# A change to a kernel

A Trainium2 kernel in raw Bass. Each change is traced through the code before it is run; then its result is given, and at the end why.

## The inputs

From the reference program:

~~~python
D_MODEL = 1024
BATCH = 1
SEQ = 1024
DEPTH = 1
N_MIXERS = 3
RMS_EPS = 1e-6
BLOCK = 128
NEG = -1e30
SWA_HEAD_DIM = 64
SWA_HEADS = D_MODEL // SWA_HEAD_DIM
SWA_KV_HEADS = SWA_HEADS // 8
SWA_GROUP = SWA_HEADS // SWA_KV_HEADS
WINDOW = 128
SB_HEAD_DIM = 64
SB_HEADS = D_MODEL // SB_HEAD_DIM
RET_QK_DIM = 256
RET_HEADS = D_MODEL // RET_QK_DIM
RET_V_DIM = 2 * RET_QK_DIM
D_FF = 4 * D_MODEL
N_A = len(range(0, DEPTH, N_MIXERS))
N_B = len(range(1, DEPTH, N_MIXERS))
N_C = len(range(2, DEPTH, N_MIXERS))
GRID_W = 64
CTX_LEN = 256
MLA_HEADS = 8
QK_NOPE = 64
QK_ROPE = 32
QK_DIM = QK_NOPE + QK_ROPE
V_DIM = 64
Q_LORA = 384
KV_LORA = 256
ROPE_THETA = 10000.0
Q_BLOCK = 128
F_GROUPS = 4
F_GROUP_DIM = 128
D_F = F_GROUPS * F_GROUP_DIM
OFF_Q = 0
OFF_KV = OFF_Q + Q_LORA
OFF_KPE = OFF_KV + KV_LORA
OFF_F = OFF_KPE + QK_ROPE
OFF_GA = OFF_F + D_F
OFF_GB = OFF_GA + D_MODEL
N_IN = OFF_GB + D_MODEL
N_EXPERTS = 16
D_EXPERT = 512
CAPACITY_FACTOR = 2
EPS = 1e-6
def setup_inputs(seed=0):
    out = dict(first_inputs(seed))
    for name, value in second_inputs(seed + 1).items():
        if name != "x":
            out[name + "_2"] = value
    return out
def setup_inputs(seed=0):
    import zlib
    import numpy as np
    out = dict(_drawn_inputs(seed))
    spreads = {}
    factors = {'attn_norm': 5.4,
     'mlp_norm': 3.021,
     'final_norm': 2.885,
     'swa_sinks': 2.858,
     'ctx_2': 8.0,
     'c_ctx_2': 8.0,
     'b_mod_2': 4.457,
     'norm1_g_2': 8.0,
     'q_a_norm_g_2': 8.0,
     'kv_a_norm_g_2': 8.0,
     'w_q_up_2': 4.603,
     'q_norm_g_2': 8.0,
     'k_norm_g_2': 8.0,
     'norm2_g_2': 8.0}
    for name, (base, spread) in spreads.items():
        noise = np.random.default_rng([zlib.crc32(name.encode()), seed]).standard_normal(out[name].shape)
        drawn = base * np.exp(spread * noise) if base else spread * noise
        out[name] = __import__('jax').numpy.asarray(drawn.astype(out[name].dtype))
    for name, factor in factors.items():
        out[name] = (out[name] * factor).astype(out[name].dtype)
    return out
~~~

## The kernel

This version passes the check below. Parts that the changes do not touch are left out, as marked.

~~~python
from contextlib import ExitStack
import numpy as np
import concourse.bass as bass
from concourse import mybir
F32 = mybir.dt.float32
F32R = mybir.dt.float32r
U32 = mybir.dt.uint32
ALU = mybir.AluOpType
ACT = mybir.ActivationFunctionType
AX = mybir.AxisListType
P = 128
T = 1024
# ... lines 13 to 15 left out
KB = 1024
MLA_SCALE = 96.0 ** -0.5
O_CONST = 0
O_RING = 7 * KB
N_RAW, N_HL = 3, 4
O_HL = O_RING + N_RAW * 4 * KB
O_X = O_HL + N_HL * 8 * KB
# ... lines 23 to 28 left out
    def wait_ge(self, sem, value):
        if self.met.get(id(sem), 0) < value:
            self.met[id(sem)] = value
            self.e.wait_ge(sem, value)
class Steps:
    def __init__(self, sem):
        self.sem, self.value, self.taken = sem, {}, 0
    def plan(self, *steps):
        for s in steps:
            assert s not in self.value, s
            self.value[s] = len(self.value) + 1
# ... lines 40 to 43 left out
    def one(self, *step):
        self.taken += 1
        assert self.value[step] == self.taken, (step, self.value[step], self.taken)
        return self.sem, 1
class Loads:
    def __init__(self, sem):
        self.sem = sem
    def at(self, n):
        return self.sem, 16 * n
class Stage:
    def __init__(self, sem, name, pool=True):
        self.pe, self.act, self.dve = (Steps(sem(f"{name}_{e}")) for e in ("products", "act", "dve"))
        self.pool = Steps(sem(f"{name}_pool")) if pool else None
# ... lines 57 to 60 left out
def f(ap):
    return ap.bitcast(F32)
# ... lines 63 to 66 left out
def _program(nc, A, out, ctx):
    def sem(name):
        return ctx.enter_context(nc.semaphore(name))
    base = (nc.sbuf_base + 31) // 32 * 32
    ctx.enter_context(nc.sbuf_tensor("arena", [P, ARENA // 4], F32))
    psum = ctx.enter_context(nc.psum_tensor("psum", [P, 8, 512], F32))
    def at(name, shape, off, dt=F32):
        return nc.alloc_sbuf_tensor_at(name, [P] + list(shape), dt, offset=base + off)
    def pair(name, shape, off_hi, off_lo):
        return at(name + "_hi", shape, off_hi, F32R), at(name + "_lo", shape, off_lo, F32R)
    def bank(b, lo=0, hi=512):
        return psum[:, b, lo:hi]
    def two(b, c0=0, c1=1024):
        return psum[:, b:b + 2, :].rearrange("p b n -> p (b n)")[:, c0:c1]
    def half(i):
        return slice(512 * i, 512 * i + 512)
    ident = at("ident", [128], O_CONST)
    ones = at("ones", [128], O_CONST + 512)
    vec = at("vec", [128], O_CONST + 1024)
    mod = at("mod", [64], O_CONST + 1536)
    gq = at("gq", [32], O_CONST + 2048)
    gk = at("gk", [32], O_CONST + 2048 + 128)
    rope = at("rope", [8, 64], O_CONST + 3072)
# ... lines 90 to 92 left out
    G1, G2, GF = vec[:, 0:8], vec[:, 8:16], vec[:, 16:24]
    N1, N2 = vec[:, 24:32], vec[:, 32:40]
    GQA, GKVA = vec[:, 40:43], vec[:, 43:45]
    BMOD = vec[:, 48:96]
    SINK = vec[:, 96:112]
    EPSV = vec[:, 112:113]
# ... lines 99 to 105 stand in the diff
        return v.unsqueeze(2).to_broadcast([P, n, P])
    turn = [0]
    def next_banks(n=1, but=()):
        b = turn[0]
        while b + n > 8 or set(but) & set(range(b, b + n)):
            b = (b + 1) % 8
        turn[0] = (b + n) % 8
        return b
# ... lines 114 to 118 left out
    def hand_over(b, n, *marks):
        for i in range(b, b + n):
            emptied[i] = marks
    class Tile:
        def __init__(self, name, i, width, done):
            self.name, self.i, self.width, self.done, self.side = name, i, width, done, 0
    tiles = []
    w_raw = [at(f"raw{i}", [1024], O_RING + i * 4 * KB) for i in range(N_RAW)]
    w_in = [Loads(sem(f"raw_in{i}")) for i in range(N_RAW)]
    w_hl = [pair(f"w{i}", [1024], O_HL + i * 8 * KB, O_HL + i * 8 * KB + 4 * KB) for i in range(N_HL)]
    w_raw_free = [None] * N_RAW
    w_hi, w_lo = sem("w_hi_made"), sem("w_lo_made")
    def tile(name, i, done, width=1024):
        tiles.append(Tile(name, i, width, done))
        return len(tiles) - 1
    def place_tiles(ring, first_ring, few, n_few):
# ... lines 135 to 141 stand in the diff
            slot_last[x.slot], place_last[x.place] = t, t
    def load_tile(sp, t):
        x = tiles[t]
        if x.raw_before is not None:
            sp.wait_ge(w_lo, x.raw_before + 1)
        for mark in (w_raw_free[x.slot] or ()) if x.load == 1 else ():
            sp.wait_ge(*mark)
        sp.e.dma_start(w_raw[x.slot][:, 0:x.width], A[x.name][x.i]).then_inc(w_in[x.slot].sem, 16)
# ... lines 150 to 152 left out
        src, (hi, lo) = w_raw[x.slot][:, 0:x.width], w_hl[x.place]
# ... lines 154 to 157 left out
    def make_hi(act, upto):
        while made["hi"] <= min(upto, len(tiles) - 1):
            x = tiles[made["hi"]]
            act.wait_ge(*w_in[x.slot].at(x.load))
            if x.place_before is not None:
                act.wait_ge(*tiles[x.place_before].done)
            for mark in resume_at.get(made["hi"], ()):
                act.wait_ge(*mark)
            src, hi, _ = parts_of(x)
            act.e.activation(hi, src, ACT.Copy).then_inc(w_hi, 1)
            made["hi"] += 1
    def make_lo(dve, upto):
        while made["lo"] <= min(upto, len(tiles) - 1):
            x = tiles[made["lo"]]
            dve.wait_ge(w_hi, made["lo"] + 1)
            src, hi, lo = parts_of(x)
            dve.e.tensor_tensor(lo, src, f(hi), ALU.subtract).then_inc(w_lo, 1)
            made["lo"] += 1
# ... lines 176 to 180 left out
    def ch(t, k, c0=0, c1=1024):
        return t[0][:, k, c0:c1], t[1][:, k, c0:c1]
    class Norm:
        def __init__(self, name, sg, n, sq, inv, width=T, slot=0, but=(), scale=None, col=0):
# ... lines 185 to 190 left out
        def plan_banks(self, but=()):
            self.b = next_banks(self.banks, but)
        def buf(self, k):
            return self.sq[1 + k % (len(self.sq) - 1) if k else 0][:, 0:self.w]
        def square(self, act, k, x, *marks):
            for mark in marks:
                act.wait_ge(*mark)
            before = k - (len(self.sq) - 1)
            if before > 0:
                act.wait_ge(*self.s.dve(self.name, "add", before))
            scale = 1.0 if self.scale is None else self.scale[:, k:k + 1]
            act.e.activation(self.buf(k), x, ACT.Square, scale=scale).then_inc(*self.s.act.one(self.name, "sq", k))
        def add(self, dve, k):
            dve.wait_ge(*self.s.act(self.name, "sq", k))
            if k > 1:
                dve.wait_ge(*self.s.dve(self.name, "add", k - 1))
            dve.e.tensor_tensor(self.buf(0), self.buf(0), self.buf(k), ALU.add).then_inc(
                *self.s.dve.one(self.name, "add", k))
        def sums(self, pe):
            claim(pe, self.b_sum)
            last = (self.s.dve(self.name, "add", self.n - 1) if self.n > 1 else self.s.act(self.name, "sq", 0))
            pe.wait_ge(*last)
            for tb in range(self.nb):
                m = pe.e.matmul(psum[:, self.b_sum, tb:tb + 1], self.sq[0][:, tb * P:(tb + 1) * P], self.inv,
                                start=tb == 0, stop=tb == self.nb - 1, skip_group_check=True)
            m.then_inc(*self.s.pe.one(self.name, "sum"))
            hand_over(self.b_sum, 1, self.s.act(self.name, "sd"))
# ... lines 218 to 223 left out
        def diag(self, dve, dg, *marks):
            r = st[:, self.slot + 1, self.col]
            dve.wait_ge(*self.s.act(self.name, "sd"))
            dve.e.reciprocal(r, st[:, self.slot, self.col]).then_inc(*self.s.dve.one(self.name, "rs"))
            dve.wait_ge(*self.s.dve(self.name, "rs"))
            for mark in marks:
                dve.wait_ge(*mark)
            dve.e.tensor_tensor(dg[:, 0:self.nb, :], ident_rows(self.nb), by_block(r, self.nb),
                                ALU.mult).then_inc(*self.s.dve.one(self.name, "dg"))
        def rows(self, pe, dg):
            claim(pe, self.b, self.banks)
            pe.wait_ge(*self.s.dve(self.name, "dg"))
            for i in range(self.banks):
                w = min(4, self.nb - 4 * i)
                m = pe.e.matmul(psum[:, self.b + i, 0:w * P], ones[:],
                                dg[:, 4 * i:4 * i + w, :].rearrange("p a b -> p (a b)"), start=True, stop=True)
            m.then_inc(*self.s.pe.one(self.name, "row"))
# ... lines 241 to 250 left out
    class Apply:
        def __init__(self, name, nm, gain, src, dst, n=8, shift=None):
# ... lines 253 to 264 left out
        def done(self, k):
            return (self.nm.s.pool if self.of_pool(k) else self.nm.s.dve)(self.name, "lo", k)
        def tmp(self, k):
            return tmp[k % 2][:, 0:self.nm.w]
        def on_dve(self, dve, x_marks, *marks):
            s = self.nm.s
            dve.wait_ge(*s.pe(self.nm.name, "row"))
            for mark in marks:
                dve.wait_ge(*mark)
            for k in range(self.n + 1):
                if k < self.n:
                    for mark in x_marks(k):
                        dve.wait_ge(*mark)
                    if k > 1:
                        dve.wait_ge(*self.done(k - 2))
                    dve.e.scalar_tensor_tensor(self.tmp(k), self.src(k), self.gain[:, k:k + 1], self.nm.row(),
                                               ALU.mult, ALU.mult).then_inc(*s.dve.one(self.name, "t", k))
                if k and not self.of_pool(k - 1):
                    self.lo(dve, k - 1).then_inc(*s.dve.one(self.name, "lo", k - 1))
# ... lines 284 to 289 left out
        def on_act(self, act, *marks):
            s = self.nm.s
            for mark in marks:
                act.wait_ge(*mark)
            for k in range(self.n):
                act.wait_ge(*s.dve(self.name, "t", k))
                hi = self.dst(k)[0]
                if self.shift is None:
                    m = act.e.activation(hi, self.tmp(k), ACT.Copy)
                else:
                    m = act.e.activation(hi, self.tmp(k), ACT.Identity, bias=self.shift[:, k:k + 1])
                m.then_inc(*s.act.one(self.name, "hi", k))
        def on_pool(self, pool):
            for k in range(self.n):
                if self.of_pool(k):
                    self.lo(pool, k).then_inc(*self.nm.s.pool.one(self.name, "lo", k))
    class NormH(Norm):
        def __init__(self, name, sg, n, sq, inv, warm=None, **other):
            super().__init__(name, sg, n, sq, inv, **other)
            self.b_sums, self.warm_at = (self.b_sum, next_banks(1, other.get("but", ()))), warm
        def plan_square(self, k):
            self.s.act.plan(*([(self.name, "sq", k)] if k < self.n - 1 else [(self.name, "sq", k, i) for i in range(2)]))
        def plan_add(self, k):
            if k:
                self.s.dve.plan(*([(self.name, "add", k)] if k < self.n - 1 else
                                  [(self.name, "add", k, i) for i in range(2)]))
# ... lines 316 to 321 left out
        def square_half(self, act, i, x, *marks):
# ... lines 323 to 325 left out
            if i == 0:
                act.wait_ge(*self.s.dve(self.name, "add", k - len(self.sq) + 1))
            scale = 1.0 if self.scale is None else self.scale[:, k:k + 1]
            act.e.activation(self.buf(k)[:, half(i)], x[:, half(i)], ACT.Square, scale=scale).then_inc(
                *self.s.act.one(self.name, "sq", k, i))
        def add_half(self, dve, i):
            k = self.n - 1
            dve.wait_ge(*self.s.act(self.name, "sq", k, i))
# ... lines 334 to 336 left out
        def sums(self, pe, i):
            claim(pe, self.b_sums[i])
            pe.wait_ge(*self.s.dve(self.name, "add", self.n - 1, i))
            for tb in range(4):
                m = pe.e.matmul(psum[:, self.b_sums[i], tb:tb + 1], self.sq[0][:, (4 * i + tb) * P:(4 * i + tb + 1) * P],
                                self.inv, start=tb == 0, stop=tb == 3, skip_group_check=True)
            m.then_inc(*self.s.pe.one(self.name, "sum", i))
            hand_over(self.b_sums[i], 1, self.s.act(self.name, "sd", i))
# ... lines 345 to 348 left out
        def diag(self, dve, dg, i):
            r = st[:, self.slot + 1, 4 * i:4 * i + 4]
            dve.wait_ge(*self.s.act(self.name, "sd", i))
            dve.e.reciprocal(r, st[:, self.slot, 4 * i:4 * i + 4]).then_inc(*self.s.dve.one(self.name, "rs", i))
            dve.wait_ge(*self.s.dve(self.name, "rs", i))
            dve.e.tensor_tensor(dg[:, 4 * i:4 * i + 4, :], ident_rows(4), by_block(r, 4), ALU.mult).then_inc(
                *self.s.dve.one(self.name, "dg", i))
        def rows(self, pe, dg):
            claim(pe, self.b, 2)
            for i in range(2):
                pe.wait_ge(*self.s.dve(self.name, "dg", i))
                pe.e.matmul(bank(self.b + i), ones[:], dg[:, 4 * i:4 * i + 4, :].rearrange("p a b -> p (a b)"),
                            start=True, stop=True).then_inc(*self.s.pe.one(self.name, "row", i))
    class ApplyH(Apply):
# ... lines 363 to 375 left out
        def done(self, k, i=1):
            return self.nm.s.dve(self.name, "lo", 0, i) if k == 0 else super().done(k)
        def on_dve(self, dve, dg, x_marks):
# ... lines 379 to 386 left out
            def lo0(i):
                hi, lo = (x[:, half(i)] for x in self.dst(0))
                dve.wait_ge(*s.act(self.name, "hi", 0, i))
                dve.e.tensor_tensor(lo, self.tmp(0)[:, half(i)], f(hi), ALU.subtract).then_inc(
# ... lines 391 to 395 left out
            for k in range(1, 9):
                if k < 8:
                    for mark in x_marks(k):
                        dve.wait_ge(*mark)
                    if k > 1:
                        dve.wait_ge(*self.done(k - 2))
# ... lines 402 to 407 left out
        def on_act(self, act, *marks):
            s = self.nm.s
            for mark in marks:
                act.wait_ge(*mark)
            for i in range(2):
                act.wait_ge(*s.dve(self.name, "t", 0, i))
                act.e.activation(self.dst(0)[0][:, half(i)], self.tmp(0)[:, half(i)], ACT.Copy).then_inc(
                    *s.act.one(self.name, "hi", 0, i))
            for k in range(1, 8):
# ... lines 417 to 485 stand in the diff
                mk.then_inc(*si.pe.one("k"))
            for i in range(2):
                mv = mm3(pe.e, bank(kv_b[2 + i]), cols(wv, k, 128), ch(U, k, 512 * i, 512 * i + 512), k == 0, k == 7)
# ... lines 489 to 498 stand in the diff
    RB = at("RB", [1024], O_HL + 24 * KB)
    r_wide = at("r_wide", [8, P], O_HL + 28 * KB)
# ... lines 501 to 508 stand in the diff
    sw = Stage(sem, "swa")
    def mx(j, n, h):
        return small[:, 16 * (j % 2) + 2 * n + h:16 * (j % 2) + 2 * n + h + 1]
    def nm_(j, n, h):
        return small[:, 32 + 16 * (j % 2) + 2 * n + h:32 + 16 * (j % 2) + 2 * n + h + 1]
    def ssum(j):
        return small[:, 64 + 16 * (j % 2):80 + 16 * (j % 2)]
    def rows_of(h):
# ... lines 517 to 526 stand in the diff
            now, nxt, far = 0 <= j < 8, j + 1 < 8, j + 2 < 8
            if now:
                sw.pe.plan(("turn", j, s))
            if s and now:
# ... lines 531 to 533 left out
            if s in (2, 3) and now:
                sw.pe.plan(("row", j, s - 2))
            if s % 2 == 0 and nxt:
# ... lines 537 to 547 left out
            if s in (2, 3) and now:
                sw.act.plan(("row", j, s - 2))
            if s == 6 and now:
                sw.act.plan(("split", j, 0))
            if s == 0 and now and nxt:
                sw.act.plan(("q", j + 1, 1, 0), ("q", j + 1, 1, 1))
            if s == 4 and far:
# ... lines 555 to 560 stand in the diff
                sw.dve.plan(("q", j + 2, 0, 0), ("q", j + 2, 0, 1))
            if now:
                sw.dve.plan(("turn", j, s))
            if s % 2 == 0 and nxt:
                sw.dve.plan(*[("max", j + 1, n, h) for n in (s, s + 1) for h in range(2)], ("minus", j + 1, s // 2))
            if s == 6 and nxt:
                sw.dve.plan(("sink", j + 1))
            if s == 0 and now:
# ... lines 569 to 572 left out
                sw.dve.plan(("split", j - 1, 1))
            if s == 5 and now:
                sw.dve.plan(("out", j, 0))
            if s == 7 and now:
# ... lines 577 to 582 stand in the diff
        if j < 6:
            return Oraw[:, half(i)], Ohi[:, half(i)], Olo[:, half(i)]
        return O1raw[:, j, half(i)], O1[0][:, j, half(i)], O1[1][:, j, half(i)]
    def v_blocks(i, x):
        src = bank(B_T[i]).rearrange("p (n h d) -> p n h d", n=4, h=2)
        return src, vz[x][:, 4 * i:4 * i + 4, :].rearrange("p n (a d) -> p n a d", d=64)[:, :, 0:3:2, :]
    def turned(j, kb, ap):
# ... lines 590 to 596 stand in the diff
            pool.e.tensor_tensor(kst[1][1][rows_of(1 - z), :], R[0][rows_of(1), :], f(kst[1][0][rows_of(1), :]),
                                 ALU.subtract).then_inc(*sw.pool.one("kl", 1, z))
        for j in range(-1, 6):
            if j > 0:
# ... lines 601 to 605 left out
            if j + 3 < 8:
                pool.wait_ge(*sw.dve("max", j + 1, 7, 1))
                pool.e.dma_start(bS[(j + 3) % 2][:], A["bias"][j + 3]).then_inc(bias_in[(j + 3) % 2].sem, 16)
# ... lines 609 to 618 left out
    def spill(pool, j, i):
        for x, o in enumerate((Ohi, Olo)):
            pool.e.dma_start(A["os"][x, j, :, half(i)].bitcast(F32R), o[:, half(i)]).then_inc(spill_out[i].sem, 16)
    def reload(pool, j):
        for x in range(2):
# ... lines 624 to 637 stand in the diff
            act.wait_ge(*sw.dve("out", j, i))
            if 0 < j < 6:
                act.wait_ge(*spill_out[i].at(2 * j))
            act.e.activation(hi, raw, ACT.Copy).then_inc(*sw.act.one("split", j, i))
        make_hi(act, T_Q[0])
        for h in range(2):
            act.wait_ge(*si.dve("k", 1))
            act.e.activation(kst[h][0][rows_of(h), :], R[0][rows_of(h), :], ACT.Copy).then_inc(*sw.act.one("k", h))
        for h in range(2):
# ... lines 647 to 655 stand in the diff
            act.wait_ge(*sw.pe("vt", i))
            act.wait_ge(*sw.dve("vz0", 0))
            act.e.activation(d, src, ACT.Copy).then_inc(*sw.act.one("vh", i))
        make_hi(act, T_Q[1])
        queries(0, 1)
        for j in range(-1, 9):
            for s in range(8):
                now, nxt, far = 0 <= j < 8, j + 1 < 8, j + 2 < 8
                if now:
# ... lines 665 to 668 left out
                    act.e.activation(turned(j, s, PT[u % 3][0]), turned(j, s, bank(B_T[u % 2])),
                                     ACT.Copy).then_inc(*sw.act.one("turn", j, s))
                if s == 1 and now:
# ... lines 672 to 674 left out
                    act.e.activation(r_wide[:].rearrange("p n (h d) -> p (n h) d", h=2),
                                     rden.unsqueeze(2).to_broadcast([P, 16, 64]),
                                     ACT.Copy).then_inc(*sw.act.one("wide", j))
# ... lines 678 to 688 left out
                if s in (2, 3) and now:
# ... lines 690 to 693 left out
                    act.e.activation(RB[:, half(i)], bank(B_Q[1]), ACT.Copy).then_inc(*sw.act.one("row", j, i))
                if s == 6 and now:
                    split(j, 0)
                if s == 0 and now and nxt:
                    queries(j + 1, 1)
                if s == 4 and far:
                    queries(j + 2, 0)
                if s == 5 and j + 3 < 8:
                    make_hi(act, T_Q[j + 3])
                if s == 5 and j in (5, 6):
                    make_hi(act, T_Q[7] + j - 4)
                if s == 7 and nxt:
# ... lines 706 to 716 stand in the diff
            dve.wait_ge(*sw.act("row", j, i))
            if j > 5:
                dve.wait_ge(*sw.pe("q", 7, 1))
            elif j:
                dve.wait_ge(*spill_out[i].at(2 * j))
            dve.e.tensor_tensor(out_of(j, i)[0], bank(B_O[i]), RB[:, half(i)],
                                ALU.mult).then_inc(*sw.dve.one("out", j, i))
        def split(j, i):
            raw, hi, lo = out_of(j, i)
            dve.wait_ge(*sw.act("split", j, i))
            dve.e.tensor_tensor(lo, raw, f(hi), ALU.subtract).then_inc(*sw.dve.one("split", j, i))
        dve.e.tensor_scalar(nsink, SINK, -1.0, None, ALU.mult).then_inc(*sw.dve.one("nsink"))
        for x in range(2):
            dve.e.memset(f(vz[x][:, :, 64:128]), 0.0).then_inc(*sw.dve.one("vz0", x))
        make_lo(dve, T_Q[0])
        for z in range(2):
# ... lines 733 to 738 stand in the diff
            dve.wait_ge(*sw.dve("vz0", 1))
# ... lines 740 to 749 stand in the diff
                    queries(j + 2, 0)
                if now:
                    u = 8 * j + s
                    hi, lo = PT[u % 3]
                    dve.wait_ge(*sw.act("turn", j, s))
                    dve.e.tensor_tensor(turned(j, s, lo), turned(j, s, bank(B_T[u % 2])), f(turned(j, s, hi)),
                                        ALU.subtract).then_inc(*sw.dve.one("turn", j, s))
                if s % 2 == 0 and nxt:
# ... lines 758 to 762 left out
                    elif j == 0:
                        dve.wait_ge(*sw.dve("kl", 0, 1))
                        dve.wait_ge(*sw.pool("kl", 1, 1))
# ... lines 766 to 775 left out
                    dve.wait_ge(*sw.dve("nsink"))
# ... lines 777 to 804 left out
                if s == 7 and j + 3 < 8:
                    make_lo(dve, T_Q[j + 3])
                if s == 7 and j in (5, 6):
                    make_lo(dve, T_Q[7] + j - 4)
    def swa_pe(pe):
        def queries(j, i, ks):
            w = use(pe, T_Q[j])
            for k in ks:
                m = mm3(pe.e, bank(B_Q[i]), cols(w, k, 128), ch(U, k, 512 * i, 512 * i + 512), k == 0, k == 7)
            if 7 in ks:
# ... lines 815 to 824 stand in the diff
            m.then_inc(*sw.pe.one("vt", i))
        queries(0, 1, range(8))
        claim(pe, B_L, 2)
        pe.wait_ge(*sw.act("k2", 1))
        pe.wait_ge(*sw.dve("kl", 0, 1))
        pe.wait_ge(*sw.pool("kl", 1, 1))
        for j in range(-1, 9):
            for s in range(8):
                now, nxt, far = 0 <= j < 8, j + 1 < 8, j + 2 < 8
                if now:
# ... lines 835 to 837 left out
                    else:
                        pe.wait_ge(*sw.dve("vl", u))
                    pe.wait_ge(*sw.act("exp", j, min(s + 1, 7), 1))
                    for h in range(2):
                        for i in range(2 if s < 7 else 1):
                            m = pe.e.transpose(bank(B_T[u % 2], 256 * h + P * i, 256 * h + P * i + P),
                                               EX[j % 2][:, s + i, h, P - P * i:2 * P - P * i], ident[:])
                    m.then_inc(*sw.pe.one("turn", j, s))
                if s and now:
                    times_v(pe, j, s - 1)
                if s == 0 and j > 0:
                    times_v(pe, j - 1, 7)
                if s in (2, 3) and now:
                    pe.wait_ge(*sw.act("wide", j))
# ... lines 852 to 858 stand in the diff
                if s % 2 == 0 and nxt:
                    c = s // 2
                    pe.wait_ge(*sw.dve("q", j + 1, c // 2, 1))
# ... lines 862 to 864 left out
                    for n in (s, s + 1):
                        k0 = max(n - 1, 0) * P
                        c0, o = 0 if n else 128, 256 * (n - s)
                        for h in range(2):
                            for x in range(2):
                                m = pe.e.matmul(psum[:, B_L + h, o + c0:o + 256],
                                                qst[(j + 1) % 2][h][:, n * P:n * P + P],
                                                kst[h][x][:, k0:n * P + P], start=x == 0, stop=x == 1)
# ... lines 873 to 883 stand in the diff
            hand_over(B_T[i], 1, sw.dve("turn", 7, 6 + i))
            hand_over(B_O[i], 1, sw.dve("out", 7, i))
    def times_v(pe, j, kb):
        u = 8 * j + kb
        pe.wait_ge(*sw.dve("turn", j, kb))
        if u == 0:
            for i in range(2):
                claim(pe, B_O[i])
            pe.wait_ge(*sw.dve("vl", 1))
# ... lines 893 to 905 left out
    xr_in = [Loads(sem(f"xr_in{i}")) for i in range(4)]
    so = Stage(sem, "so")
# ... lines 908 to 924 left out
    def so_pool(pool):
        for i in range(4):
            pool.wait_ge(*sw.pe("turn", 6 + i // 2, 7))
            pool.e.dma_start(X[:, 2 * i:2 * i + 2, :], A["xT"][:, 2 * i:2 * i + 2, :]).then_inc(xr_in[i].sem, 16)
# ... lines 929 to 979 left out
    mraw_in = [Loads(sem(f"mraw_in{i}")) for i in range(2)]
    srow_in = Loads(sem("srow_in"))
    ml = Stage(sem, "mlp", pool=False)
# ... lines 983 to 1034 left out
        tiles[T_UP[i]].done = ml.pe("up", i, 1)
    def row_load(pool, who):
# ... lines 1037 to 1040 left out
        pool.e.dma_start(srow[:], A[("c_b", "cc_b")[who]]).then_inc(srow_in.sem, 16)
    def mod_load(pool, n):
        if n < 128:
# ... lines 1044 to 1047 left out
            pool.e.dma_start(mraw[n % 2][:], A["w_mod"][mod_jobs[n][1]]).then_inc(mraw_in[n % 2].sem, 16)
# ... lines 1049 to 1053 left out
    def mod_step(dve, n):
# ... lines 1055 to 1058 left out
        dst = (modb if i % 2 else mod)[:, c:c + 1]
        dve.e.tensor_tensor_reduce(mraw[n % 2][:], mraw[n % 2][:], srow[:, half(i % 2)], 1.0, 0.0, ALU.mult, ALU.add,
                                   dst).then_inc(*ml.dve.one("mod", n))
# ... lines 1062 to 1331 left out
        def one(g):
            act.wait_ge(*fo.pe("e", g))
            act.e.activation(ex[:, 3 * g:3 * g + 3], psum[:, g_b[g] + 1, 0:3], ACT.Copy,
                             accum_out=y512[:, g:g + 1]).then_inc(*fo.act.one("e", g))
# ... lines 1336 to 1664 left out
    tiles[T_KPE].side = 32
# ... lines 1666 to 1932 left out
        act.e.activation(d, s, ACT.Copy, scale=rk[:, n:n + 1]).then_inc(*hd.act.one("v", n))
# ... lines 1934 to 2049 left out
    S = psum[:, 0:5, :].rearrange("p b n -> p (b n)")
# ... lines 2051 to 2158 left out
    def attn_pe(pe):
        def turn_heads(who, h, i):
            D, nb, _ = heads_of(who)
# ... lines 2162 to 2181 left out
        for n in STEPS:
# ... lines 2183 to 2225 left out
            if x and x[0] == "row":
                _, c, i = x
# ... lines 2228 to 2241 left out
    def attn_act(act):
        def turn_heads(who, h, i):
            D, nb, dst = heads_of(who)
# ... lines 2245 to 2250 left out
            scale = 1.0
            if who == "turn_q":
                act.wait_ge(*hd.dve("gqk"))
                scale = GQK[0:96, :]
# ... lines 2255 to 2315 left out
    def attn_dve(dve):
        def turn_heads(who, h, i):
            D, nb, dst = heads_of(who)
            w = min(512, nb * P - 512 * i)
            hi, lo = (x[0:96, 512 * i:512 * i + w] for x in dst[h % 2])
            src = psum[0:96, t_bank(who, h, i), 0:w]
# ... lines 2322 to 2511 left out
        def add(j, sl, *mark):
            dve.wait_ge(*mg.dve("ga", j, mark[0] if mark else 1))
            dve.wait_ge(*ts_in[j % 2].at(j // 2 + 1))
            dve.e.tensor_tensor(mtm[j % 2][:, sl], mtm[j % 2][:, sl], tsl[j % 2][:, sl], ALU.add).then_inc(
                *mg.dve.one("sum", j, *mark))
# ... lines 2517 to 2601 left out
    row = [at(f"row{i}", [1024], O_V + (40 + 4 * i) * KB) for i in range(5)]
# ... lines 2603 to 2630 left out
    def router_pool(pool):
        pool.e.dma_start(wr[:], A["w_r"]).then_inc(wr_in.sem, 16)
        for r in range(16):
            pool.wait_ge(*rt.act("row", r))
            dst = A["h2s"] if r < 8 else out
            n = r % 8
            pool.e.dma_start(dst[n * P:n * P + P, :], row[r % 5][:]).then_inc(row_out[r % 5].sem, 16)
    def router_act(act):
# ... lines 2639 to 2648 left out
        act.e.activation(lgT[0:16, :], two(lg_b)[0:16, :], ACT.Copy).then_inc(*rt.act.one("lgT"))
        act.wait_ge(*rt.dve("sub"))
        act.e.activation(aff[:], aff[:], ACT.Exp).then_inc(*rt.act.one("exp"))
        for r in range(16):
# ... lines 2653 to 2656 left out
            act.e.activation(row[r % 5][:], two(row_b[r]), ACT.Copy).then_inc(*rt.act.one("row", r))
        make_hi(act, T_E0 + 3)
        act.wait_ge(*rt.pe("g2"))
        act.e.activation(g2b[:], two(g2_b), ACT.Copy).then_inc(*rt.act.one("g2"))
    def router_dve(dve):
# ... lines 2662 to 2676 left out
        e.tensor_reduce(sm8, lg, AX.X, ALU.max).then_inc(*rt.dve.one("max"))
        dve.wait_ge(*rt.dve("max"))
        e.tensor_tensor(aff[:], lg, by_expert(sm8), ALU.subtract).then_inc(*rt.dve.one("sub"))
        dve.wait_ge(*rt.act("exp"))
        e.tensor_reduce(su8, aff[:], AX.X, ALU.add).then_inc(*rt.dve.one("sum"))
# ... lines 2682 to 2709 left out
        e.scalar_tensor_tensor(step[:], ib, 512.0, ia, ALU.add, ALU.subtract).then_inc(*rt.dve.one("step"))
# ... lines 2711 to 2713 left out
        e.scalar_tensor_tensor(icf[:], ib, 512.0, step[:], ALU.add, ALU.subtract).then_inc(*rt.dve.one("icf"))
# ... lines 2715 to 2717 left out
    def router_pe(pe):
# ... lines 2719 to 2740 left out
        for r in range(16):
            src, n = (H2, X)[r // 8], r % 8
# ... lines 2743 to 2768 left out
    xg_in = [Loads(sem(f"xg_in{i}")) for i in range(2)]
    ye_out = [Loads(sem(f"ye_out{i}")) for i in range(2)]
    moe = Stage(sem, "moe", pool=False)
# ... lines 2772 to 2808 left out
    ring_x = [at(f"rawx{i}", [1024], O_X + 4 * i * KB) for i in range(8)]
    for i in range(15):
        free = [rt.act("h2", 7), mg.pe("n4", "row", 1), mg.dve("lo", 7, 1)]
        if i >= 10:
            free += [row_out[k].at(4 if k == 0 else 3) for k in range(5)]
        w_raw_free.append(free)
    w_raw_free += [[rt.pe("row", 15)]] * 8
    w_raw += ring_a + ring_x
# ... lines 2817 to 2823 stand in the diff
        if e_ > 1:
            pool.wait_ge(*moe.pe("turn", e_ - 2))
        else:
            pool.wait_ge(*rt.pe("row", 7))
# ... lines 2828 to 2830 left out
        pool.e.indirect_dma_start(
            out=xg[i][:], out_offset=None, in_=A["h2s"],
# ... lines 2833 to 2851 left out
    def moe_act(act):
        def turn_in(e_):
# ... lines 2854 to 2856 left out
            act.e.activation(flat(xe[e_ % 2][0]), two(xe_b), ACT.Copy).then_inc(*moe.act.one("xe", e_))
# ... lines 2858 to 2868 left out
        for e_ in range(16):
            for c in range(4):
                if e_ < 15:
                    make_hi(act, T_G[e_ + 1, c, 1] + 3)
                if c == 0:
# ... lines 2874 to 2876 left out
                    act.e.activation(flat(hT[0]), bank(ht_b), ACT.Copy).then_inc(*moe.act.one("ht", e_))
# ... lines 2878 to 2884 left out
    def moe_dve(dve):
        def turn_in(e_):
            hi, lo = xe[e_ % 2]
            dve.wait_ge(*moe.act("xe", e_))
            dve.e.tensor_tensor(flat(lo), two(xe_b), f(flat(hi)), ALU.subtract).then_inc(*moe.dve.one("xe", e_))
# ... lines 2890 to 2895 left out
        def scale(e_):
# ... lines 2897 to 2908 left out
        for e_ in range(16):
            for c in range(4):
                if e_ < 15:
                    make_lo(dve, T_G[e_ + 1, c, 1] + 3)
                if c == 0:
                    dve.wait_ge(*moe.act("ht", e_))
                    dve.e.tensor_tensor(flat(hT[1]), bank(ht_b), f(flat(hT[0])), ALU.subtract).then_inc(
# ... lines 2916 to 2976 left out
    with nc.Block() as block:
        @block.sync
        def _(e):
            sp = Eng(e)
            in_sp(sp)
            weights_sp(sp)
            sp.wait_ge(*ye_out[0].at(8))
            sp.wait_ge(*ye_out[1].at(8))
            for k in range(5):
                sp.wait_ge(*row_out[k].at(4 if k == 0 else 3))
        @block.gpsimd
        def _(e):
# ... lines 2989 to 2993 left out
        def _(e):
# ... lines 2995 to 2999 left out
        def _(e):
# ... lines 3001 to 3005 left out
        def _(e):
# ... lines 3007 to 3041 left out
def lay_out(x, attn_norm, mlp_norm, final_norm, swa_w_qkv, swa_sinks, swa_w_o, mlp_w_up, mlp_w_down,
# ... lines 3043 to 3050 left out
    def vec(v):
# ... lines 3052 to 3097 left out
def kernel(**inputs):
# ... lines 3099 to 3101 left out
    arrays, A = {}, {}
    for name, a in lay_out(**{k: np.asarray(v) for k, v in inputs.items()}).items():
        arrays[f"in_{name}"] = a
        A[name] = nc.dram_tensor(f"in_{name}", a.shape, F32, kind="ExternalInput").ap()
    for name, shape in SCRATCH.items():
        A[name] = nc.dram_tensor(name, shape, F32, kind="Internal").ap()
# ... lines 3108 to 3111 left out
~~~

## The check

Each version is built for the chip and then run in the instruction-level simulator with its race detector on. The run must end, and the outputs must be finite and agree with the reference within bounds. A version can fail by a data race, a semaphore race, a deadlock, NaN or inf, wrong values, a read of memory that it has not written, or a refusal by the build. The simulator fills memory that was never written with NaN and refuses most reads of bytes that still belong to an earlier tile. The race detector takes semaphore waits and drains, with what follows from them, as order. Queue order serves between TensorE's matmuls and transposes, except in the row-tile case below; on another engine it does not order a compute instruction's write after an earlier compute instruction's read, whatever the distance. It also counts as data races, when nothing orders them, two engines on one PSUM bank and 32-partition quadrant, reads included; two matmuls from different row tiles of one tiling mode into one bank and quadrant; and two Pool instructions in which different Q7 cores both read or both write the same 16 partitions, the cores being counted from each operand's start partition. A wait on an engine's compute instruction covers its earlier compute instructions. Most reads of SBUF or PSUM bytes last written under another tensor's name are refused, padding included.

## Change 1, to the kernel above

~~~diff
--- before.py
+++ after.py
@@ -99,7 +99,7 @@
     INV1024, INV384, INV256 = vec[:, 113:114], vec[:, 114:115], vec[:, 115:116]
     INV_EPS, EPSEPS = vec[:, 117:119], vec[:, 119:120]
     GQD, GKD, GQK = vec[:, 124:125], vec[:, 125:126], vec[:, 126:127]
-    consts = Loads(sem("consts_in"))
+    consts, vec_in = Loads(sem("consts_in")), Loads(sem("vec_in"))
     def ident_rows(n):
         return ident[:, None, :].to_broadcast([P, n, P])
     def by_block(v, n):
@@ -135,7 +135,7 @@
         assert n_few % few == 0
         slot_last, place_last, count = {}, {}, {}
         for t, x in enumerate(tiles):
-            x.slot = t % N_RAW if t < first_ring else ring[(t - first_ring) % len(ring)]
+            x.slot = t % few if t < n_few else t % N_RAW if t < first_ring else ring[(t - first_ring) % len(ring)]
             x.place = t % few if t < n_few else (t - n_few) % N_HL
             x.raw_before, x.place_before = slot_last.get(x.slot), place_last.get(x.place)
             x.load = count[x.slot] = count.get(x.slot, 0) + 1
@@ -417,69 +417,96 @@
                 act.wait_ge(*s.dve(self.name, "t", k))
                 act.e.activation(self.dst(k)[0], self.tmp(k), ACT.Copy).then_inc(*s.act.one(self.name, "hi", k))
     X = at("X", [8, 1024], O_X)
-    x_in = [Loads(sem(f"x_in{i}")) for i in range(4)]
+    x_in = [Loads(sem(f"x_in{i}")) for i in range(8)]
     sq = [at(f"sq{i}", [1024], O_V + (48 + 4 * i) * KB) for i in range(3)]
     dg = at("dg", [8, P], O_V + 56 * KB)
     tmp = [at(f"tmp{i}", [1024], O_V + 4 * i * KB) for i in range(2)]
     U = pair("U", [8, 1024], O_U, O_U + 32 * KB)
     kst = [pair(f"k{h}", [1024], O_V + (16 + 4 * h) * KB, O_V + (24 + 4 * h) * KB) for h in range(2)]
     vz = pair("vz", [8, 192], O_V + 32 * KB, O_V + 38 * KB)
-    R = [at(f"R{i}", [1024], O_X + (16 + 4 * i) * KB) for i in range(2)]
-    si = Stage(sem, "in")
+    R = [at(f"R{i}", [1024], O_X + (18 + 4 * i) * KB) for i in range(2)]
+    RX = at("RX", [1024], O_RING + 8 * KB)
+    si = Stage(sem, "in", pool=False)
     nm1 = NormH("n1", si, 8, sq, INV1024, warm=120)
-    nm1.plan_banks()
-    for k in range(8):
-        nm1.plan_square(k)
-        nm1.plan_add(k)
+    nm1.b = nm1.b_sum
+    kv_b = [next_banks(1, (0, 1, 2, 3)) for _ in range(4)]
+    si.act.plan(("uh", 0), ("uh", 1))
+    si.dve.plan(("ul", 0), ("ul", 1))
+    for k in range(2, 8):
+        si.act.plan(("n1", "sq", k - 2), ("uh", k))
+        si.dve.plan(("ul", k))
+        nm1.plan_add(k - 1)
+    nm1.plan_square(6)
+    nm1.plan_square(7)
+    nm1.plan_add(7)
+    si.pe.plan(("k",), ("v",))
     nm1.plan_end()
-    u1 = ApplyH("u", nm1, G1, lambda k: X[:, k, :], lambda k: ch(U, k))
-    kv_b = [next_banks(1, (nm1.b, nm1.b + 1)) for _ in range(4)]
-    vt_b = [next_banks() for _ in range(2)]
-    si.pe.plan(("k",), ("v",))
-    si.dve.plan(("k", 0), ("k", 1))
+    si.act.plan(("row", 0), ("row", 1))
+    si.dve.plan(("n1", "rs", 1), ("n1", "dg", 1), ("k", 0), ("k", 1), ("v", 0), ("v", 1))
     T_K = tile("w_k", 0, si.pe("k"))
     T_V = tile("w_v", 0, si.pe("v"))
     def in_sp(sp):
-        for i in range(4):
-            sp.e.dma_start(X[:, 2 * i:2 * i + 2, :], A["xT"][:, 2 * i:2 * i + 2, :]).then_inc(x_in[i].sem, 16)
+        sp.e.dma_start(vec[:], A["vec"]).then_inc(vec_in.sem, 16)
+        load_tile(sp, T_K)
+        for k in range(8):
+            sp.e.dma_start(X[:, k, :], A["xT"][:, k, :]).then_inc(x_in[k].sem, 16)
+            if k == 0:
+                load_tile(sp, T_V)
     def in_pool(pool):
-        for dst, src in ((ident, "ident"), (ones, "ones"), (vec, "vec"), (gq, "gq"), (gk, "gk"), (rope, "rope")):
+        for dst, src in ((ident, "ident"), (ones, "ones"), (gq, "gq"), (gk, "gk"), (rope, "rope")):
             pool.e.dma_start(dst[:], A[src]).then_inc(consts.sem, 16)
-        u1.on_pool(pool)
     def in_act(act):
-        for k in range(7):
-            nm1.square(act, k, X[:, k, :], x_in[k // 2].at(1))
+        make_hi(act, T_K)
+        act.wait_ge(*vec_in.at(1))
+        for k in range(8):
+            if k == 1:
+                make_hi(act, T_V)
+            elif k > 1:
+                nm1.square(act, k - 2, X[:, k - 2, :])
+            act.wait_ge(*x_in[k].at(1))
+            act.e.activation(U[0][:, k, :], X[:, k, :], ACT.Copy, scale=G1[:, k:k + 1]).then_inc(*si.act.one("uh", k))
+        nm1.square(act, 6, X[:, 6, :])
         for i in range(2):
             nm1.square_half(act, i, X[:, 7, :])
-        act.wait_ge(*consts.at(6))
         nm1.warm(act)
-        make_hi(act, T_V)
+        make_hi(act, T_V + 1)
         for i in range(2):
             nm1.root(act, i)
-        u1.on_act(act)
+        for i in range(2):
+            act.wait_ge(*si.pe("n1", "row", i))
+            act.e.activation(RX[:, half(i)], bank(nm1.b + i), ACT.Copy).then_inc(*si.act.one("row", i))
     def in_dve(dve):
-        for k in range(1, 7):
-            nm1.add(dve, k)
+        make_lo(dve, T_K)
+        dve.wait_ge(*vec_in.at(1))
+        for k in range(8):
+            if k == 1:
+                make_lo(dve, T_V)
+            dve.wait_ge(*si.act("uh", k))
+            dve.e.scalar_tensor_tensor(U[1][:, k, :], X[:, k, :], G1[:, k:k + 1], f(U[0][:, k, :]), ALU.mult,
+                                       ALU.subtract).then_inc(*si.dve.one("ul", k))
+            if k > 1:
+                nm1.add(dve, k - 1)
         for i in range(2):
             nm1.add_half(dve, i)
-        make_lo(dve, T_V)
-        dve.wait_ge(*consts.at(6))
-        nm1.diag(dve, dg, 0)
-        u1.on_dve(dve, dg, lambda k: [x_in[k // 2].at(1)])
+        make_lo(dve, T_V + 1)
+        dve.wait_ge(*consts.at(5))
+        for i in range(2):
+            nm1.diag(dve, dg, i)
         for i in range(2):
             dve.wait_ge(*si.pe("k"))
-            dve.e.tensor_scalar(R[0][:, half(i)], bank(kv_b[i]), 0.125, None, ALU.mult).then_inc(*si.dve.one("k", i))
+            dve.wait_ge(*si.act("row", i))
+            dve.e.scalar_tensor_tensor(R[0][:, half(i)], bank(kv_b[i]), 0.125, RX[:, half(i)], ALU.mult,
+                                       ALU.mult).then_inc(*si.dve.one("k", i))
+        for i in range(2):
+            dve.wait_ge(*si.pe("v"))
+            dve.e.tensor_tensor(R[1][:, half(i)], bank(kv_b[2 + i]), RX[:, half(i)], ALU.mult).then_inc(
+                *si.dve.one("v", i))
     def in_pe(pe):
-        pe.wait_ge(*consts.at(6))
-        for i in range(2):
-            nm1.sums(pe, i)
-        nm1.rows(pe, dg)
-        hand_over(nm1.b, 2, si.dve("u", "t", 7))
         wk, wv = use(pe, T_K), use(pe, T_V)
         for b in kv_b:
             claim(pe, b)
         for k in range(8):
-            pe.wait_ge(*u1.done(k))
+            pe.wait_ge(*si.dve("ul", k))
             for i in range(2):
                 mk = mm3(pe.e, bank(kv_b[i]), cols(wk, k, 128), ch(U, k, 512 * i, 512 * i + 512), k == 0, k == 7)
             if k == 7:
@@ -489,10 +516,15 @@
         mv.then_inc(*si.pe.one("v"))
         for i in range(2):
             hand_over(kv_b[i], 1, si.dve("k", i))
+            hand_over(kv_b[2 + i], 1, si.dve("v", i))
+        pe.wait_ge(*consts.at(5))
+        for i in range(2):
+            nm1.sums(pe, i)
     qst = [[at(f"q{z}{h}", [1024], O_V + (8 * z + 4 * h) * KB, F32R) for h in range(2)] for z in range(2)]
     PT = [pair(f"PT{i}", [512], O_V + (44 + 4 * i) * KB, O_V + (46 + 4 * i) * KB) for i in range(3)]
     bS = [at(f"bS{i}", [2, 256], O_V + (56 + 2 * i) * KB) for i in range(2)]
     EX = [at(f"EX{z}", [8, 2, 256], O_X + 16 * z * KB) for z in range(2)]
+    qr = at("qr", [2, 8, 2, 256], O_X)[:, :, 0, :, 0:128]
     Ohi, Olo = pair("O", [1024], O_HL + 16 * KB, O_HL + 20 * KB)
     Oraw = at("Oraw", [1024], O_HL + 20 * KB)
     O1raw = at("O1raw", [8, 1024], O_U + 32 * KB)
@@ -501,8 +533,8 @@
     O1 = U
     nsink = modb[:, 0:16]
     sink_e, rden = small[:, 96:112], small[:, 112:128]
-    B_Q, B_L = (nm1.b, nm1.b + 1), kv_b[0]
-    B_T, B_O = vt_b, (kv_b[2], kv_b[3])
+    B_Q, B_L = (2, 3), kv_b[0]
+    B_T, B_O = (0, 1), (kv_b[2], kv_b[3])
     bias_in = [Loads(sem(f"bias_in{i}")) for i in range(2)]
     spill_out = [Loads(sem(f"os_out{i}")) for i in range(2)]
     spill_in = [Loads(sem(f"os_in{i}")) for i in range(2)]
@@ -517,10 +549,10 @@
         return slice(64 * h, 64 * h + 64)
     T_Q = [tile("w_q", j, ("q", j)) for j in range(8)]
     sw.pe.plan(("q", 0, 0), ("vt", 0), ("vt", 1), ("q", 0, 1))
-    sw.act.plan(("k", 0), ("k", 1), ("k2", 0), ("k2", 1), ("v", 0), ("v", 1), ("q", 0, 0, 0), ("q", 0, 0, 1),
+    sw.act.plan(("k", 0), ("k", 1), ("k2", 0), ("k2", 1), ("q", 0, 0, 0), ("q", 0, 0, 1),
                 ("vh", 0), ("vh", 1), ("q", 0, 1, 0), ("q", 0, 1, 1))
-    sw.dve.plan(("nsink",), ("vz0", 0), ("vz0", 1), ("kl", 0, 0), ("kl", 0, 1), ("q", 0, 0, 0), ("q", 0, 0, 1),
-                ("vl", 0), ("vl", 1), ("q", 0, 1, 0), ("q", 0, 1, 1))
+    sw.dve.plan(("nsink",), ("vz0", 0), ("vz0", 1), ("kl", 0, 0), ("kl", 0, 1), ("qr", 0, 0), ("q", 0, 0, 0),
+                ("q", 0, 0, 1), ("vl", 0), ("vl", 1), ("qr", 0, 1), ("q", 0, 1, 0), ("q", 0, 1, 1))
     sw.pool.plan(("kl", 1, 0), ("kl", 1, 1))
     for j in range(-1, 9):
         for s in range(8):
@@ -555,6 +587,10 @@
                 sw.act.plan(("q", j + 2, 0, 0), ("q", j + 2, 0, 1))
             if s == 7 and nxt:
                 sw.act.plan(("sink", j + 1))
+            if s == 0 and now and nxt:
+                sw.dve.plan(("qr", j + 1, 1))
+            if s == 4 and far:
+                sw.dve.plan(("qr", j + 2, 0))
             if s == 1 and now and nxt:
                 sw.dve.plan(("q", j + 1, 1, 0), ("q", j + 1, 1, 1))
             if s == 5 and far:
@@ -577,6 +613,9 @@
                 sw.dve.plan(("split", j, 0))
     for j in range(8):
         tiles[T_Q[j]].done = sw.pe("q", j, 1)
+    w_raw_free[2] = [sw.dve("qr", 7, 1)]
+    def by_block2(x):
+        return x.rearrange("p (z h c) -> p z h c", z=2, h=2)
     def o1_marks(k, i):
         return (spill_in[k // 5].at((10, 2)[k // 5]),) if k < 6 else (sw.dve("split", k, i),)
     def out_of(j, i):
@@ -590,7 +629,7 @@
         return ap.rearrange("p (h q) -> p h q", h=2)[:, :, 0:256 if kb < 7 else 128]
     def swa_pool(pool):
         for z in range(2):
-            pool.wait_ge(*si.dve("u", "t", 7))
+            pool.wait_ge(*si.pe("n1", "row", 1))
             pool.e.dma_start(bS[z][:], A["bias"][z]).then_inc(bias_in[z].sem, 16)
         for z in range(2):
             pool.wait_ge(*sw.act("k", 1))
@@ -624,14 +663,11 @@
             pool.e.dma_start(O1[x][:, j, :], A["os"][x, j].bitcast(F32R)).then_inc(spill_in[j // 5].sem, 16)
     def swa_act(act):
         def queries(j, i):
-            act.wait_ge(*sw.pe("q", j, i))
+            act.wait_ge(*sw.dve("qr", j, i))
             if j > 1:
                 act.wait_ge(*sw.pe("logits", j - 2, 3))
-            else:
-                act.wait_ge(*u1.done(7))
-                act.wait_ge(*u1.done(6))
             for h in range(2):
-                act.e.activation(qst[j % 2][h][rows_of(h), half(i)], bank(B_Q[i])[rows_of(h), :],
+                act.e.activation(by_block2(qst[j % 2][h][rows_of(h), half(i)]), qr[rows_of(h)],
                                  ACT.Copy).then_inc(*sw.act.one("q", j, i, h))
         def split(j, i):
             raw, hi, _ = out_of(j, i)
@@ -647,9 +683,6 @@
             act.wait_ge(*sw.act("k", h))
             act.e.activation(kst[h][0][rows_of(1 - h), :], f(kst[h][0][rows_of(h), :]),
                              ACT.Copy).then_inc(*sw.act.one("k2", h))
-        for i in range(2):
-            act.wait_ge(*si.pe("v"))
-            act.e.activation(R[1][:, half(i)], bank(kv_b[2 + i]), ACT.Copy).then_inc(*sw.act.one("v", i))
         queries(0, 0)
         for i in range(2):
             src, d = v_blocks(i, 0)
@@ -706,11 +739,15 @@
                     act.wait_ge(*sw.dve("sink", j + 1))
                     act.e.activation(sink_e, sink_e, ACT.Exp).then_inc(*sw.act.one("sink", j + 1))
     def swa_dve(dve):
+        def by_row(j, i):
+            dve.wait_ge(*sw.pe("q", j, i))
+            dve.e.tensor_tensor(qr, by_block2(bank(B_Q[i])), by_block2(RX[:, half(i)]), ALU.mult).then_inc(
+                *sw.dve.one("qr", j, i))
         def queries(j, i):
             for h in range(2):
                 dve.wait_ge(*sw.act("q", j, i, h))
-                dve.e.tensor_tensor(qst[j % 2][h][rows_of(1 - h), half(i)], bank(B_Q[i])[rows_of(h), :],
-                                    f(qst[j % 2][h][rows_of(h), half(i)]),
+                dve.e.tensor_tensor(by_block2(qst[j % 2][h][rows_of(1 - h), half(i)]), qr[rows_of(h)],
+                                    f(by_block2(qst[j % 2][h][rows_of(h), half(i)])),
                                     ALU.subtract).then_inc(*sw.dve.one("q", j, i, h))
         def out(j, i):
             dve.wait_ge(*sw.pe("times_v", j, 3 + 4 * i))
@@ -733,6 +770,7 @@
             dve.wait_ge(*sw.act("k", 0))
             dve.e.tensor_tensor(kst[0][1][rows_of(z), :], R[0][rows_of(0), :], f(kst[0][0][rows_of(0), :]),
                                 ALU.subtract).then_inc(*sw.dve.one("kl", 0, z))
+        by_row(0, 0)
         queries(0, 0)
         for i in range(2):
             dve.wait_ge(*sw.act("vh", i))
@@ -740,10 +778,15 @@
             src, d0 = v_blocks(i, 0)
             dve.e.tensor_tensor(v_blocks(i, 1)[1], src, f(d0), ALU.subtract).then_inc(*sw.dve.one("vl", i))
         make_lo(dve, T_Q[1])
+        by_row(0, 1)
         queries(0, 1)
         for j in range(-1, 9):
             for s in range(8):
                 now, nxt, far = 0 <= j < 8, j + 1 < 8, j + 2 < 8
+                if s == 0 and now and nxt:
+                    by_row(j + 1, 1)
+                if s == 4 and far:
+                    by_row(j + 2, 0)
                 if s == 1 and now and nxt:
                     queries(j + 1, 1)
                 if s == 5 and far:
@@ -815,10 +858,14 @@
                 m.then_inc(*sw.pe.one("q", j, i))
         for b in B_Q:
             claim(pe, b)
-        queries(0, 0, range(8))
+        queries(0, 0, range(4))
+        nm1.rows(pe, dg)
+        for i in range(2):
+            hand_over(nm1.b + i, 1, si.act("row", i))
+        queries(0, 0, range(4, 8))
         for i in range(2):
             claim(pe, B_T[i])
-            pe.wait_ge(*sw.act("v", i))
+            pe.wait_ge(*si.dve("v", i))
             for n in range(4):
                 m = pe.e.transpose(bank(B_T[i], n * P, n * P + P),
                                    R[1][:, 512 * i + n * P:512 * i + n * P + P], ident[:])
@@ -852,7 +899,7 @@
                     if s == 3:
                         pe.wait_ge(*sw.act("row", j, 0))
                     elif j < 7:
-                        pe.wait_ge(*sw.dve("q", j + 1, 1, 1))
+                        pe.wait_ge(*sw.dve("qr", j + 1, 1))
                     for n in range(4):
                         m = pe.e.transpose(bank(B_Q[1], n * P, n * P + P), r_wide[:, 4 * (s - 2) + n, :], ident[:])
                     m.then_inc(*sw.pe.one("row", j, s - 2))
@@ -873,11 +920,11 @@
                     m.then_inc(*sw.pe.one("logits", j + 1, c))
                 if far:
                     if s == 0:
-                        pe.wait_ge(*sw.dve("q", j + 1, 0, 1))
+                        pe.wait_ge(*sw.dve("qr", j + 1, 0))
                     if s == 4:
-                        pe.wait_ge(*(sw.act("row", j, 1) if now else sw.dve("q", 0, 1, 1)))
+                        pe.wait_ge(*(sw.act("row", j, 1) if now else sw.dve("qr", 0, 1)))
                     queries(j + 2, s // 4, (2 * (s % 4), 2 * (s % 4) + 1))
-        hand_over(B_Q[0], 1, sw.dve("q", 7, 0, 1))
+        hand_over(B_Q[0], 1, sw.dve("qr", 7, 0))
         hand_over(B_Q[1], 1, sw.act("row", 7, 1))
         for i in range(2):
             hand_over(B_L + i, 1, sw.dve("max", 7, 7, 1))
@@ -2817,7 +2864,7 @@
     w_in += [Loads(sem(f"ring_in{i}")) for i in range(23)]
     place_tiles([(T_E0 + k) % N_RAW for k in range(N_RAW)] + list(range(N_RAW, N_RAW + 23)), T_E0, 2, T_Q[7] + 1)
     def weights_sp(sp):
-        for t in range(len(tiles)):
+        for t in range(2, len(tiles)):
             load_tile(sp, t)
     def gather(pool, e_):
         i = e_ % 2
~~~

### Trace

1. The hunks in order.
- `vec_in` is a new semaphore, split from `consts`.
- `x.slot` alternates over raw slots 0 and 1 for t < 10.
- The input stage gets eight `x_in`, `R` moved to O_X+18K, `RX` on O_RING+8K (slot 2's bytes), and new plans. U = X·G1 is made without the norm, and k and v are scaled by `RX` on the way out.
- `in_pe` runs products first, then sums.
- `qr` is a view over O_X, inside the EX area. `B_Q`=(2,3), `B_T`=(0,1).
- Plans gain `qr` steps, and `w_raw_free[2]` and `by_block2` are added.
- The `bS` load waits for row 1. Act and dve `queries` read `qr`. `by_row` is added on Vector.
- PE puts `nm1.rows` inside queries(0,0), and the waits for `B_Q` become `qr` waits. `weights_sp` starts at 2.

2. Step orders of `si`. ACT issues uh0, uh1, sq0, uh2, ..., sq5, uh7, sq6, two halves of sq7, the roots, row0, row1. The plan loop gives the same list. DVE issues ul0, ul1, ul2, add1, ..., ul7, add6, the add7 halves, rs/dg 0, rs/dg 1, k0, k1, v0, v1, as planned. PE issues k, v, sums, rows. `plan_end` is not printed, but the explicit rs/dg 1 plans fit it. These orders agree.

3. Could the prologue deadlock? `make_hi(act, T_V + 1)` handles tile 2, place 0, and waits for T_K's `si.pe("k")`. PE k needs ul 7, which needs uh 7, and ACT issued that earlier. DVE `add(k-1)` needs sq k-1, issued at ACT's trip k+1 with no need of that add; sq3 waits add1, sq6 waits add4. DVE `make_lo(T_V+1)` waits on w_hi 3, after PE k. PE `sums` need only the add halves. `rows` need dg, which follows that lo. No cycle appears.

4. Who owns raw slot 2? Tiles 0..9 use slots 0 and 1; tile 10 takes slot 1, tile 11 slot 2. Tile 11 has load 1, so SP waits `sw.dve("qr", 7, 1)`, the last reader of `RX`. That step is issued at j=6, s=0, before tile 11's hi at j=6, s=5. `RX` is written by ACT under its own name, each half after its own row, before any slot 2 load. Closed.

5. `R` at O_X+18K..26K lies over X[4..6]. R[0] is written after `si.pe("k")` (all ul) and `si.act("row", i)` (all squares). `dg` shares sq2: dg half 0 waits sd 0 and then rs 0, a DVE wait that covers the earlier adds. `bS` lies on the same bytes and waits for row 1, the last reader of dg. Each reuse is ordered.

6. Banks. With b_sum=0 and second sum bank 1, the skip list gives kv_b = 4,5,6,7. Rows go to 0,1 after the claim on sd. The vt transposes claim 0,1 after `si.act("row", i)`. Query banks 2,3 are fresh. PE opens the query group in bank 2, writes rows in 0 and 1, then resumes bank 2; the PSUM page ties `first_mm` clearing to one bank, so the partial sum survives. The round-robin counter ends at 0 instead of 2, if the unseen init is as assumed; later claims are not all printed.

7. Arithmetic and operands. The inverse RMS is per token, which is the free column, so scaling q, k, v after the products is equal. The 0.125 remains on k. `by_row` has one PSUM input and one SBUF input. The two SBUF inputs of `queries` both start in `rows_of(h)`, so quadrants match. `vec` is waited by ACT and DVE; PE reaches it through the adds. `ones` and `ident` have `consts.at(5)` with five loads.

8. Shape of `qr`: [P,2,8,2,256] indexed `[:, :, 0, :, 0:128]` gives [P,2,2,128], 512 values, at EX[z][:,0,h,0:128]. For n=0 logits start at c0=128, and transposes of block 0 read 128:256 only, so those bytes are spare as far as the printed lines show. R starts at 18K, above qr's 16K..17.5K.

9. There is one `qr` buffer for all queries. Who orders its rewrite? Readers are ACT `q(j,i,h)` and DVE `q(j,i,h)`; the writer `by_row` waits only `sw.pe("q", j, i)`. First trips on DVE:
- by_row(0,0) writes qr.
- queries(0,0): waits act q(0,0,h), reads qr, increments dve q(0,0,0) and q(0,0,1).
- vl 0, vl 1: wait `sw.act("vh", i)` and `sw.dve("vz0", 1)`.
- make_lo(T_Q[1]): waits w_hi 4.
- by_row(0,1): waits sw.pe("q",0,1), writes all of qr.

The ACT reads are covered, as DVE waited for act q(0,0,1). The DVE reads in queries(0,0) need a wait that reaches dve q(0,0,1).

10. Each candidate is followed. vz0 1 is an earlier DVE step than q(0,0,·), so it does not cover it. ACT vh waits pe vt and `vz0 0`; ACT's latest needed DVE step before it is qr(0,0), also before the reads. pe vt waits `si.dve("v", i)` and the bank claim on `si.act("row", i)`, both older. PE queries(0,1) adds nothing: T_Q[0] is ready and bank 3 is fresh. w_hi 4 comes from ACT's tile 3, which waits its load (SP waited w_lo 2) and `si.pe("v")`; T_Q[0]'s lo is older too. Pool's kl feeds only later waits. Hence nothing orders the qr read of dve q(0,0,1) before the write of qr(0,1). By the check, Vector queue order does not order a write after an earlier read, at any distance. This is a race on every schedule.

11. Do loop trips repeat it? by_row(j+2,0) at s=4 follows reads at s=1. For j≥0, PE's turn at s=3 feeds later waits, and times_v waits `sw.dve("turn", ...)`, issued after the reads. by_row(j+1,1) at s=0 follows reads at s=5 of the previous trip; PE times_v(·,6) at s=7 waits DVE turn 6 before finishing q(·,1), which covers them. For j=-1 the max/minus lines are partly left out, so those are not judged. The prologue stays alone as the finding, since all its lines are printed.

12. PSUM reuse: PE waits `sw.dve("qr", j + 1, 0)` before writing bank 2 again, and by_row is the only reader. That part is sound.

13. Weighing: no build fault and no deadlock were found, and the values are algebraically right. The unguarded overwrite of `qr` by `by_row(0, 1)` after DVE's own reads in `queries(0, 0)` is certain under the stated detector. The forecast is a data race.

Verdict before the run: it fails with a data race (chance of passing: 8 in 100).

### Result

The version failed with a data race.

~~~text
RaceCondition: Single-core race (core 0)
WRITE(qr_102) without proper synchronization with prior op READ(qr_102) which is DVE instruction #34, but this WRITE is only synchronized with DVE instructions through #33.
Prior Instruction I-4618 : DVE TensorTensor wait:S[swa_act]>=5 out=[dt.float32r@q00_88_set+65536:[[1024, 64], [1, 512]]] in=[dt.float32@qr_102_set:[[8192, 64], [4096, 2], [256, 2], [1, 128]], dt.float32@q00_88_set:[[1024, 64], [1, 512]]] op=AluOpType.subtract  update:S[swa_dve]++1
Current Instruction I-4629 : DVE TensorTensor wait:S[swa_products]>=4 out=[dt.float32@qr_102_set:[[8192, 128], [4096, 2], [256, 2], [1, 128]]] in=[dt.float32@psum_set+1536:[[4096, 128], [1, 512]], dt.float32@RX_87_set+512:[[1024, 128], [1, 512]]] op=AluOpType.mult  update:S[swa_dve]++1
~~~

## Trying a fix

Steps 9 and 10 found this: I-4629, waiting `swa_products` at 4, is `by_row(0, 1)`; I-4618, waiting `swa_act` at 5, is `queries(0, 0)`'s h=0 read, DVE #34. Only #33 is covered. To cure this, `by_row` can await the preceding query's second DVE read.

~~~diff
--- before.py
+++ after.py
@@ -742,4 +742,6 @@
         def by_row(j, i):
             dve.wait_ge(*sw.pe("q", j, i))
+            if j or i:
+                dve.wait_ge(*sw.dve("q", j if i else j - 1, 1 - i, 1))
             dve.e.tensor_tensor(qr, by_block2(bank(B_Q[i])), by_block2(RX[:, half(i)]), ALU.mult).then_inc(
                 *sw.dve.one("qr", j, i))
~~~

The wait names the last of the two DVE reads before each rewrite of `qr`, so it covers both, and through their own waits the ACT reads. Each named step is issued earlier on DVE, so no deadlock follows and no plan count changes. The remaining risk is a second fault that the first hid, likely in left-out EX lines sharing O_X or in later bank claims; the printed lines show none. Chance of passing: 80 in 100.

The patched version passed the check.

The run confirms that the added wait removes the reported race and that no further fault shows in this check; the patched version was not run on a chip. It cures the fault and keeps the single `qr`. "Only #33 is covered" is inexact: the message covers DVE instructions through #33.

## Why change 1 failed

The check states the rule: Vector queue order does not order a write after an earlier read. Before the change, `queries` read the banks, which PE rewrote after waiting for those reads.

On a chip, likely only the checker objects. The Trainium skill's PSUM page calls the queue strict FIFO, and one intervening DVE op removed the staleness that the VectorE page measured. That measurement was read-after-write, so write-after-read here is not run.

The trace in hindsight. The forecast was right; steps 9 and 10 decided it and hold. The message names the h=0 read alone; the trace spoke of `q(0,0,1)`, whose wait covers both. Step 6 assumed the left-out init for the banks, and the message confirms only that bank 3 feeds `by_row(0, 1)`. Step 8 rested on left-out EX lines, and the patched version's pass shows no fault there.

Step 11 left the j=-1 trip open: the printed PE waits before `by_row(1, 0)` reach `("q", 0, 0, 1)`, not `("q", 0, 1, 1)`. The patched version's pass shows no race at that place. Step 11 is also too broad for `by_row(1, 1)`, issued at j=0, s=0: the reads before it and the end of PE's `("q", 1, 1)` fall in the j=-1 trip, where `times_v` does not run, so the cover that it names is absent there. Left-out Vector lines may supply another. The build doubts are settled, since the simulator ran.

To carry over. When a change routes successive results through one shared scratch buffer, check that a semaphore wait or a drain, or what follows from them, orders each rewrite after all earlier reads, including those by the writing engine itself unless it is TensorE, and trace the prologue separately from the loop.
